# A change to a kernel

A Trainium2 kernel in raw Bass. Each change is traced through the code before it is run; then its result is given, and at the end why.

## The inputs

From the reference program:

~~~python
D_MODEL = 2048
BATCH = 1
SEQ = 256
DEPTH = 2
N_EVEN = (DEPTH + 1) // 2
N_ODD = DEPTH // 2
N_MEM = 256
RMS_EPS = 1e-6
D_FF = 4 * D_MODEL
DN_HEADS = 8
DN_HEAD_DIM = 128
DN_WIDTH = DN_HEADS * DN_HEAD_DIM
DN_CONV = 3
DN_CHUNK = 64
SC_WIDTH = D_MODEL - DN_WIDTH
SC_CONV = 3
EV_IN = 4 * DN_WIDTH + 4 * DN_HEADS + 3 * SC_WIDTH
EV_OUT = DN_WIDTH + SC_WIDTH
DSA_PATTERNS = ((128, 1), (512, 4), (2048, 16))
DSA_GROUPS = len(DSA_PATTERNS)
DSA_HEADS_PER_GROUP = 4
DSA_HEAD_DIM = 128
DSA_HEADS = DSA_GROUPS * DSA_HEADS_PER_GROUP
DSA_QKV = DSA_HEADS * DSA_HEAD_DIM
DSA_OUT = DSA_HEADS_PER_GROUP * DSA_HEAD_DIM
REL_BUCKETS = 32
REL_MAX_DIST = 1024
NEG_INF = -1e30
RW_HEADS = 8
RW_HEAD_DIM = 64
RW_WIDTH = RW_HEADS * RW_HEAD_DIM
RW_DECAY_LORA = 64
RW_AAA_LORA = 64
RW_GATE_LORA = 128
RW_SPLITS = (RW_WIDTH, RW_WIDTH, RW_WIDTH, RW_DECAY_LORA, RW_DECAY_LORA, RW_AAA_LORA, RW_AAA_LORA, RW_GATE_LORA)
RW_IN = sum(RW_SPLITS)
RW_GN_EPS = 64e-5
XA_HEADS = 4
~~~

The reference program's inputs, by name, type and shape:

~~~text
x: float32 [1, 256, 2048]
mem: float32 [1, 256, 2048]
rel_bias: float32 [32, 12]
norm_mix: float32 [2, 2048]
norm_xattn: float32 [2, 2048]
norm_mem: float32 [2, 2048]
norm_ffn: float32 [2, 2048]
xa_wq: float32 [2, 2048, 512]
xa_wk: float32 [2, 2048, 512]
xa_wv: float32 [2, 2048, 512]
xa_wo: float32 [2, 512, 2048]
xa_qn: float32 [2, 128]
xa_kn: float32 [2, 128]
ffn_w1: float32 [2, 2048, 8192]
ffn_w2: float32 [2, 8192, 2048]
ev_w_in: float32 [1, 2048, 7200]
ev_w_out: float32 [1, 2048, 2048]
dn_conv: float32 [1, 3072, 3]
dn_a_log: float32 [1, 2, 8]
dn_dt_bias: float32 [1, 2, 8]
dn_norm: float32 [1, 128]
sc_conv: float32 [1, 1024, 3]
od_w_in: float32 [1, 2048, 6528]
od_w_out: float32 [1, 1024, 2048]
ca_qn: float32 [1, 128]
ca_kn: float32 [1, 128]
rw_mu: float32 [1, 1920]
rw_w0: float32 [1, 2, 512]
rw_w2: float32 [1, 2, 64, 512]
rw_a0: float32 [1, 2, 512]
rw_a2: float32 [1, 2, 64, 512]
rw_g2: float32 [1, 128, 512]
rw_k_k: float32 [1, 512]
rw_k_a: float32 [1, 512]
rw_r_k: float32 [1, 8, 64]
rw_ln_w: float32 [1, 512]
rw_ln_b: float32 [1, 512]
~~~

## The kernel

This version passes the check below. Parts that the changes do not touch are left out, as marked.

~~~python
from contextlib import ExitStack
import concourse.bass as bass
from concourse import mybir
P = 128
D = 2048
S = 256
NT = S // P
KD = D // P
RAW = 4
SPLIT = 4
AHEAD = SPLIT
UNIT = 1024
# ... lines 13 to 35 left out
RW_F = RW_W // P
# ... lines 37 to 88 left out
def build(nc, x_in, mem_in, stream, small, wide, masks, bias_table, rel_bias, bias_line, bias_rows, x_out):
# ... lines 90 to 94 left out
    with ctx:
# ... lines 96 to 150 left out
        def R(at, *shape):
# ... lines 152 to 166 left out
        s_dve, s_act, s_pool = sem("s_dve"), sem("s_act"), sem("s_pool")
# ... lines 168 to 213 left out
        s_rc, s_rF, s_rRA, s_rbk, s_rM, s_rMAT, s_rbt, s_rBK, s_rz1, s_rz1s = (
            sem(n) for n in ("s_rc", "s_rF", "s_rRA", "s_rbk", "s_rM", "s_rMAT", "s_rbt", "s_rBK", "s_rz1", "s_rz1s"))
# ... lines 216 to 221 left out
        squares = W(8192, NT, D)
# ... lines 223 to 278 left out
        class Gemm:
# ... lines 280 to 296 left out
            def row_part(self, c, lhsT, first, last, k_tiles=KD, k_ready=None, after_unit=None, by_token=False):
                g = self.chunk0 + c
                acc = self.banks(c) if first == 0 else bank[2 * (g % 2):2 * (g % 2) + 2]
                for n in range(first, last):
# ... lines 301 to 306 left out
                    if (k % 2, t, j) == (0, 0, 0) or n == first:
# ... lines 308 to 409 left out
        def act_norm(act, name, hT_free, between=None):
# ... lines 411 to 413 left out
            nc.scalar.activation(squares[:, 0, :], x[:, 0, :], ACT.Square, accum_out=ss[:, 0:1]).then_inc(s_sq, 1)
# ... lines 415 to 417 left out
            if between:
                between()
            for b in range(8):
                act_hi_half(act, name, b, hT_hi)
        def dve_norm(dve, name, hT_free, between=None):
# ... lines 423 to 425 left out
            dve_step(nc.vector.tensor_tensor_reduce(out=squares[:, 1, :], in0=x[:, 1, :], in1=x[:, 1, :], scale=1.0,
# ... lines 427 to 435 left out
            if between:
                between()
# ... lines 438 to 837 left out
        def split_in_turn(write, eng, l, c, turn, last, which=range(8)):
# ... lines 839 to 905 left out
                            m = nc.vector.tensor_tensor(half, half, wide_bank(starts[name][0] + c, i)[:, 0:S], ADD)
                            if i % 2:
                                m.then_inc(taken, 1)
                        dve.wait_ge(s_uh, turn * 4 + (4 * FF_TURNS * l + c + 1))
                        nc.vector.tensor_tensor(u_lo[:, 4 * c:4 * c + 4, :].rearrange("p k s -> p (k s)"), usq[:, c],
                                                f32(u_hi[:, 4 * c:4 * c + 4, :].rearrange("p k s -> p (k s)")), SUB).then_inc(s_u, 1)
                        continue
                    banks, taken = chunk_banks(name, c)
                    halved = last and (l, c) == (1, 7)
                    if not halved:
                        dve.wait_ge(s_used, turn * FF_UNITS + chunk_done(name, c))
                    for t in range(NT):
                        if halved and t == 0:
                            dve.wait_ge(s_end, 1)
                        elif halved:
                            dve.wait_ge(s_used, turn * FF_UNITS + chunk_done(name, c))
                        cols = x[:, t, (c - 4) * 512:(c - 3) * 512]
                        nc.vector.scalar_tensor_tensor(out=cols, in0=banks[t][:, :], scalar=linv[:, t:t + 1], in1=cols,
                                                       op0=MULT, op1=ADD).then_inc(taken, 1)
            run_turns(dve, l, one_turn)
            next_lo[0] += FF_TURNS * FF_UNITS
            if l == 0:
                for b in range(6, 8):
                    dve_lo_half(dve, "mix1", b, hT_hi, hT_lo)
        SMALL, MASKS, HALF = 5, LEVELS - 1, P // 2
        HALVES = [slice(0, HALF), slice(HALF, P)]
        SIDES = [(HALVES[0], HALVES[1]), (HALVES[1], HALVES[0])]
        def side_of(ap, level, right):
            size = 1 << level
            if len(ap.shape) == 3:
                return ap.rearrange("p m (n two s) -> p m n two s", two=2, s=size)[:, :, :, int(right)]
            return ap.rearrange("p (n two s) -> p n two s", two=2, s=size)[:, :, int(right)]
        def level_mask(d, level):
            i = C["level"].start + (d * MASKS + level) * HALF
            return const[:, i:i + HALF].unsqueeze(1).broadcast_to([P, 4, HALF])
        def nth(group, level, d, first=0, count=LEVELS):
            return (group * count + level - first) * 2 + d + 1
        def iv_p_of(group, level, d):
            return nth(group, level, d, 1, LEVELS - 1)
        def act_inv_diag(act, group, AT, d):
            if group:
                act.wait_ge(iv_mt[d], group * MASKS)
            for rows in HALVES:
                m = nc.scalar.activation(iv_diag[rows, d], AT[rows, :, rows], ACT.Copy)
            m.then_inc(iv_a, 1)
        def pool_inv_mask(pool, group, views, level, d):
            MT = views[3]
            n = group * MASKS + level
            if n >= len(MT):
                before, its_level = divmod(n - len(MT), MASKS)
                pool.wait_ge(iv_p if its_level else iv_t,
                             iv_p_of(before, its_level, d) if its_level else nth(before, 0, d))
            if level == 0:
                pool.wait_ge(iv_a, 2 * group + d + 1)
            nc.gpsimd.tensor_tensor(MT[n % len(MT)][:, d], iv_diag[:, d], level_mask(d, level), MULT).then_inc(iv_mt[d], 1)
        def pe_inv_level(pe, group, views, AT, level, between):
            T, Tt, Pm, MT, _ = views
            for d in range(2):
                pe.wait_ge(iv_t, nth(group, level - 1, d))
                if level < MASKS:
                    pe.wait_ge(iv_mt[d], group * MASKS + level + 1)
                    mask = MT[(group * MASKS + level) % len(MT)]
                    for m in range(4):
                        for rows in HALVES:
                            i = nc.tensor.matmul(aux[d][rows, m * HALF:(m + 1) * HALF], lhsT=mask[rows, d, m, :],
                                                 rhs=T[rows, d, m, :], start=True, stop=True)
                else:
                    left, right = SIDES[d]
                    for m in range(4):
# ... lines 975 to 981 stand in the diff
                if level == MASKS:
                    left, right = SIDES[d]
                    for m in range(4):
# ... lines 985 to 990 stand in the diff
                    for j in range(2 if level == SMALL else 1):
                        for rows in HALVES:
                            lhsT, rhs = ((Tt[rows, d, m, :], side_of(Pm[rows, d, m], level, d == 1)),
                                         (Pm[rows, d, m, :], side_of(Tt[rows, d, m], level, d == 0)))[j]
                            at = (4 * j + m) * 32
# ... lines 996 to 1002 stand in the diff
                pe.wait_ge(s_rMAT, 4)
            if group == 0:
                pe.wait_ge(s_D, 2)
                pe.wait_ge(s_eg, 2)
            for level in range(1, LEVELS):
                pe_inv_level(pe, group, views, AT, level, between)
        def act_inv(act, group, views, between):
            _, Tt, Pm, _, Tf = views
            for level in range(1, LEVELS):
                for d in range(2):
                    act.wait_ge(iv_p, iv_p_of(group, level, d))
                    if iv_p_of(group, level, d) > 2:
                        act.wait_ge(iv_q, iv_p_of(group, level, d) - 2)
# ... lines 1016 to 1028 stand in the diff
            if group >= 2 and d == 0:
                dve.wait_ge(iv_f, group - 1)
            dve.wait_ge(iv_mt[d], group * MASKS + 1)
            eye = const[:, C["eye"]].unsqueeze(1).broadcast_to([P, 4, HALF])
            nc.vector.tensor_tensor(Tt[:, d], eye, MT[group * MASKS % len(MT)][:, d], SUB).then_inc(iv_tt, 1)
            dve.wait_ge(iv_tt, nth(group, 0, d, 0, SMALL))
            nc.vector.transpose(flat(T[:, d]), flat(Tt[:, d])).then_inc(iv_t, 1)
        def dve_inv(dve, group, views, between):
            T, Tt, Pm, MT, Tf = views
            flat = lambda v: v.rearrange("p m s -> p (m s)")
            for level in range(1, LEVELS):
                for d in range(2):
                    dve.wait_ge(iv_q, iv_p_of(group, level, d))
                    if level == MASKS:
                        left, right = SIDES[d]
                        nc.vector.tensor_scalar(Tf[left, d, :, right],
                                                aux[d][left, 2 * P:2 * P + 4 * HALF].rearrange("p (m n) -> p m n", n=HALF),
                                                -1.0, None, MULT).then_inc(iv_t, 1)
                        between(2 * level - 2 + d)
                        continue
                    for j, (dst, right) in enumerate(((T, d == 1), (Tt, d == 0))[:2 if level == SMALL else 1]):
                        v = side_of(dst[:, d], level, right)
                        got = aux[d][:, (2 + j) * P:(3 + j) * P].rearrange("p (m n s) -> p m n s", m=4, s=1 << level)
                        i = nc.vector.tensor_tensor(v, v, got, SUB)
                    i.then_inc(iv_t, 1)
                    if level < SMALL:
                        dve.wait_ge(iv_t, nth(group, level, d))
                        nc.vector.transpose(flat(Tt[:, d]), flat(T[:, d])).then_inc(iv_tt, 1)
                    between(2 * level - 2 + d)
        def pool_clear(Tf):
            return nc.gpsimd.memset(Tf, 0.0)
        dn_qT, dn_kT = W(0, DN_H, S), W(2048, DN_H, S)
        dn_k, dn_v = W(4096, NT, DN_W), W(6144, NT, DN_W)
        gate = W(8192, NT, DN_W)
        yscT = W(10240, 8, S)
        G = 12288
        stage = [W(G + 1032 * i, 4, S + 2) for i in range(2)]
        conv = [W(G + 2064 + 1024 * i, 4, S) for i in range(2)]
        cgate = W(G + 4112, 4, S)
        abT = W(17408, S)[0:32]
        dn_vT = W(6144, DN_H, S)
        sc_conv = W(G + 2048, 4, S)
        q_sq, k_sq = M(2048, NT, DN_H, P), M(0, NT, DN_H, P)
        dn_AT = [M(3072, 2, 4, P), W(G, 2, 4, P)]
        dn_Tt = [R(1024, 2, 4, P), W(G + 2048, 2, 4, P)]
        QKT = [M(2048, 2, 4, P), H(0, 2, 4, P)]
        Dm = M(0, 2, 4, P)
        qTg = [H(1024, 2, 2, P), H(1536, 2, 2, P)]
        eg = W(G + 3584, 2, 2, P)
        vb1, vb2, kd1, vn1, vn2, S1 = (H(2560 + 512 * i, 2, 2, P) for i in range(6))
        dn_inv = [(V(at, 2, 4, HALF), V(at + 512, 2, 4, HALF), W(G + 3072, 2, 4, HALF),
                   [W(G + 4096 + 512 * i, 2, 4, HALF) for i in range(4)] + [H(6144 + 512 * i, 2, 4, HALF) for i in range(2)], Tt)
                  for V, at, Tt in ((W, G + 1024, dn_Tt[0]), (H, 7168, dn_Tt[1]))]
        o_tok = W(6144, NT, DN_H, P)
        o_sq = H(5632, NT, 2, P)
        y_tok = W(G + 2048, NT, DN_H, P)
        def stat(at, n=32):
            return st[:, 128 + at:128 + at + n].rearrange("p (t n) -> p t n", t=NT)
        abv, beta, xb, ax, soft, decay_g = stat(0, 64), stat(64), stat(96), stat(128), stat(160), stat(192)
        ea = st[:, 128 + 224:128 + 240]
        cum, ecum = stat(240, 64), stat(304, 64)
        dn_ms, dn_sd, dn_rn = stat(368), stat(400), stat(432)
        rq = stat(464, 16)
        abk, nec, ncum = stat(480), stat(512), stat(544)
        kds = stat(0)
        o_ss, o_ms, o_sd, o_r = (st[:, 128 + 576 + 16 * i:128 + 592 + 16 * i] for i in range(4))
        FIRST = (0, 1)
        N_SC = 6
        decay_rows = W(17664, NT, 8, 16)
        def conv_w(name, tile, tap):
# ... lines 1099 to 1111 left out
        def pe_even(pe):
# ... lines 1113 to 1118 left out
                nc.tensor.matmul(out, lhsT=ab_hi[:, cols], rhs=hT_hi[:, k, :], start=k == 0, stop=False)
                nc.tensor.matmul(out, lhsT=ab_hi[:, cols], rhs=hT_lo[:, k, :], start=False, stop=False)
                m = nc.tensor.matmul(out, lhsT=ab_lo[:, cols], rhs=hT_hi[:, k, :], start=False, stop=k == KD - 1)
            m.then_inc(s_ab, 1)
            def turn_gates(u):
                if u == 3:
                    pe.wait_ge(s_abv, 1)
                    for t in range(NT):
                        m = nc.tensor.transpose(aux[1][:, 32 * t:32 * t + 32], abT[:, t * P:(t + 1) * P], ident[0:32, 0:32])
                    m.then_inc(s_ab, 1)
            qkv.column_chunk(1)
            qkv.column_chunk(2, after_unit=turn_gates)
            for c in range(3, 6):
                qkv.column_chunk(c)
            for c in range(2):
                Gemm(pe, "ev_gate").row_chunk(c, hT_tile, after_unit=lambda u, c=c: pe_delta_head(pe, c - 2, u))
            for c in range(N_SC):
                Gemm(pe, "ev_sc").column_chunk(c, after_unit=lambda u, c=c: pe_delta_head(pe, c, u))
            ev_out = Gemm(pe, "ev_out")
            def row_tile(k, t):
                return hT_tile((SC_TILE + DN_TILE)[k], t)
            def early_rows(first, last):
                ev_out.row_part(0, row_tile, first, last, k_ready=lambda k: pe.wait_ge(s_yT, SC_READY[k]))
            for hp in range(DN_GROUPS):
                def between(slot):
                    for step in range(5):
                        if hp and slot == DN_PE["tail"][step]:
                            pe_delta_tail(pe, hp - 1, step)
                    for d in range(2):
                        for piece in PIECES[d]:
                            if hp + 1 < DN_GROUPS and slot == DN_PE[piece][d]:
                                pe_delta_pre(pe, hp + 1, d, piece)
                    if slot == 20 or (slot == 23 and hp + 1 < DN_GROUPS):
                        pe.wait_ge(s_D, min(2 * hp + 4, 2 * DN_GROUPS))
                        pe_fill(bank[7], 4 if slot == 20 else 5)
                    elif slot == 23:
                        pe.wait_ge(s_os, DN_GROUPS - 1)
                        early_rows(0, 6)
                pe_inv(pe, hp, dn_inv[hp % 2], [dn_AT[hp % 2][:, d] for d in range(2)], between)
            for step in range(5):
                pe_delta_tail(pe, DN_GROUPS - 1, step)
                if step < 4:
                    early_rows(6 + EARLY_ROWS[step], 6 + EARLY_ROWS[step + 1])
            def turn_heads(u):
                if u > 1:
                    return
                pe.wait_ge(s_y, u + 1)
                for b in range(2 * u, 2 * u + 2):
                    for i in range(2):
                        for t in range(NT):
                            m = nc.tensor.transpose(aux[b][:, (2 * i + t) * P:(2 * i + t + 1) * P],
                                                    y_tok[:, t, 2 * b + i, :], ident)
                    m.then_inc(s_yt, 1)
            def first_chunks(out):
                half = KD // 2 * NT * 3
                early_rows(24, half)
                pe.wait_ge(s_os, DN_GROUPS)
                out.row_part(1, row_tile, 0, half, after_unit=turn_heads)
                out.row_part(0, row_tile, half, 2 * half, k_ready=lambda k: pe.wait_ge(s_yT, 5 + (k - KD // 2) // 2))
                out.row_part(1, row_tile, half, 2 * half)
                return 2
            pe_out_cross(pe, 0, "ev_out", KD, row_tile, first_chunks)
        EARLY_ROWS = (0, 4, 8, 14, 18)
        SC_READY = (1, 2, 2, 3, 3, 4, 4, 4)
        SC_TILE, DN_TILE = (4, 12, 13, 14, 15, 5, 6, 7), (0, 1, 2, 3, 8, 9, 10, 11)
        DN_GROUPS = 4
        OUT_BANK = (0, 0, 0, 2)
        def tail_bank(hp, n):
            return bank[n + (6 if hp + 1 == DN_GROUPS else 0)]
# ... lines 1188 to 1194 stand in the diff
            return {"cum": bank[cum_bank], "mask": bank[cum_bank + 1], "kk": bank[pair], "kq": bank[pair + 1]}
        def pe_delta_head(pe, c, u):
            if (c, u) == (-1, 0):
                pe.wait_ge(s_silu, 6)
                pe.wait_ge(s_abv, 2)
                pe_delta_turn(pe, dn_vT, 0)
            elif (c, u) == (0, 1):
                pe_delta_turn(pe, dn_kT, 4)
            elif (c, u) == (1, 1):
                pe_delta_turn(pe, dn_qT, 8)
            elif (c, u) == (2, 1):
                pe.wait_ge(s_g, 1)
                pe.wait_ge(s_kv_a, 12)
                for t in range(NT):
                    for kind, masks_ in enumerate(((1, 3), (2, 0))):
                        for d in range(2):
                            at = t * 32 + kind * 16 + 8 * d
                            m = nc.tensor.matmul(aux[1][:, at:at + 8], lhsT=const_of("causal", masks_[d]),
                                                 rhs=decay_g[:, t, 8 * d:8 * d + 8], start=True, stop=True)
                m.then_inc(s_head_pe, 1)
                for d in range(2):
                    for t in range(NT):
                        m = nc.tensor.matmul(aux[2][:, (2 * d + t) * P:(2 * d + t + 1) * P], lhsT=eightfold(decay_rows, t),
                                             rhs=const_of("causal", 2 * d + 1), start=True, stop=True)
                m.then_inc(s_head_pe, 1)
            elif (c, u) == (3, 1):
                pe.wait_ge(s_head_act, 1)
                for d in range(2):
                    for piece in ("cum", "mask"):
                        pe_delta_pre(pe, 0, d, piece)
            elif (c, u) == (4, 1):
                for piece in ("kk", "kq"):
                    pe_delta_pre(pe, 0, 0, piece)
        def pe_delta_turn(pe, src, before):
            for b in range(4):
                if before:
                    pe.wait_ge(s_kv_a, before - 3 + b)
                for t in range(NT):
                    for i in range(2):
                        m = nc.tensor.transpose(aux[b][:, (2 * t + i) * P:(2 * t + i + 1) * P],
                                                src[:, 2 * b + i, t * P:(t + 1) * P], ident)
                m.then_inc(s_kvt, 1)
        def pe_delta_pre(pe, hp, d, piece):
            out = pre_banks(hp, d)[piece]
            if hp == 0 and piece in ("kk", "kq"):
                pe.wait_ge(s_D, 2)
            elif piece in ("kk", "kq"):
                pe.wait_ge(s_AT, 2 * hp)
            elif hp == 1 and d == 0:
                pe.wait_ge(s_AT, 2)
            elif hp:
                pe.wait_ge(s_eg if piece == "cum" else s_D, 2 * hp + d)
            if hp == 1 and piece == "kk":
                wait_chunks_taken(pe, after("ev_sc"))
            if piece in ("cum", "mask"):
                pe.wait_ge(s_head_dve, 2)
                if piece == "mask":
                    nc.tensor.matmul(four(out), lhsT=eye_r[:, :], rhs=neg_r[:, d:d + 1, :].broadcast_to([P, 4, P]),
                                     start=True, stop=False)
                for i in range(2):
                    h = 2 * hp + i
                    own = pick[:, 8 * d + h:8 * d + h + 1].broadcast_to([P, P])
                    m = nc.tensor.matmul(out[:, i * S:(i + 1) * S], lhsT=own, rhs=rowsT[:, d, :], start=piece == "cum",
                                         stop=piece == "cum" or i == 1)
                m.then_inc(s_pre if piece == "cum" else s_mask, 1)
                return
            for i in range(2):
                h = 2 * hp + i
                for t in range(NT):
# ... lines 1264 to 1268 left out
        def pe_delta_tail(pe, hp, step):
# ... lines 1270 to 1304 left out
            else:
                pe.wait_ge(s_vn2s, hp + 1)
                pe.wait_ge(s_qtg, 2 * hp + 2)
                for t in range(NT):
                    d1, d2 = (0, 1) if t == 0 else (1, 0)
                    for i in range(2):
                        out = bank[OUT_BANK[hp]][:, (2 * t + i) * P:(2 * t + i + 1) * P]
                        qkt = QKT[hp % 2]
# ... lines 1313 to 1316 left out
        def take_turned(act, dst, first):
            act.wait_ge(s_kvt, first + 4)
# ... lines 1319 to 1322 left out
        def act_even(act):
# ... lines 1324 to 1399 left out
            for hp in range(DN_GROUPS):
                def between(slot):
                    for step in range(3):
                        if hp and slot == DN_ACT["tail"][step]:
                            act_delta_tail(act, hp - 1, (step,))
                    for d in range(2):
                        if hp + 1 < DN_GROUPS and slot == DN_ACT["pre"][d]:
                            act_delta_pre(act, hp + 1, d)
                        if hp + 1 < DN_GROUPS and slot == DN_ACT["diag"][d]:
                            act_delta_diag(act, hp + 1, d)
                    if hp + 1 == DN_GROUPS and slot == 6:
                        act_output_hi(act, 0)
                    if hp + 1 == DN_GROUPS and 7 <= slot < 7 + AHEAD:
                        act.wait_ge(s_o, DN_GROUPS - 1)
                        hi_upto(act, starts["ev_out"][1] + slot - 6)
                act_inv(act, hp, dn_inv[hp % 2], between)
# ... lines 1416 to 1479 left out
        def dve_even(dve):
# ... lines 1481 to 1574 left out
            for d in range(2):
                dve_inv_first(dve, 0, dn_inv[0], d)
            take_output(5)
            for hp in range(DN_GROUPS):
                def between(slot):
                    if hp and slot == DN_DVE["R"]:
                        dve_delta_R(dve, hp - 1)
                    if hp and slot == DN_DVE["out"]:
                        dve_delta_out(dve, hp - 1)
                    if hp and slot == DN_DVE["squares"]:
                        dve_delta_squares(dve, hp - 1)
                    for d in range(2):
                        if hp + 1 < DN_GROUPS and slot == DN_DVE["QKT"][d]:
                            dve_delta_QKT(dve, hp + 1, d)
                        if hp + 1 < DN_GROUPS and slot == DN_DVE["AT"][d]:
                            dve_delta_AT(dve, hp + 1, d)
                        if hp + 1 < DN_GROUPS and slot == DN_DVE["first"][d]:
                            dve_inv_first(dve, hp + 1, dn_inv[(hp + 1) % 2], d)
                    if hp + 1 == DN_GROUPS and 7 <= slot < 7 + AHEAD:
                        lo_upto(dve, starts["ev_out"][1] + slot - 6)
                    if hp + 1 == DN_GROUPS and slot == 8:
                        dve_output_lo(dve, 0)
                dve_inv(dve, hp, dn_inv[hp % 2], between)
# ... lines 1598 to 1624 left out
        def dve_delta_QKT(dve, hp, d):
            dve.wait_ge(s_kkq, hp + 1)
            dve.wait_ge(s_D, 2 * hp + d + 1)
            for m, t, j in each_of(hp, d):
                nc.vector.scalar_tensor_tensor(out=QKT[hp % 2][:, d, m], in0=pre_banks(hp, d)["kq"][:, m * P:(m + 1) * P],
# ... lines 1630 to 1724 left out
        osc = [W(16128, DSA_G, S), W(16896, DSA_G, S), R(6656, DSA_G, S)]
# ... lines 1726 to 2042 left out
        kn_wide = R(2048, NT * RW_H, RW_N)
# ... lines 2044 to 2046 left out
        wide_w = R(4096, 2560)
        w2, a2, g2, w0 = (wide_w[:, WD[n]] for n in ("w2", "a2", "g2", "w0"))
        rpr = W(16640, RW_F, S)
        MAT = [V(0, 2, 4, 4, P) for V in (R, H)]
        RA = [V(4096, 2, NT, 2, P) for V in (R, H)]
        btl, ktl = ([V(at, 2, NT, P) for V in (R, H)] for at in (5120, 5632))
        rw_Tt = [R(6144, 2, 4, P), W(11264, 2, 4, P)]
        Fx, BK = H(6144, 2, NT, 3, P), H(7680, 2, 2, P)
        rw_inv = [(V(at, 2, 4, HALF), V(at + 512, 2, 4, HALF), W(12288, 2, 4, HALF),
                   [W(13312 + 512 * i, 2, 4, HALF) for i in range(6)], Tt)
                  for V, at, Tt in ((R, 7168, rw_Tt[0]), (W, 10240, rw_Tt[1]))]
# ... lines 2058 to 2068 left out
        def pe_rwkv(pe):
# ... lines 2070 to 2117 left out
            for f in range(RW_F):
                def between(slot):
                    if f == 0 and slot in (3, 7):
                        pe.wait_ge(s_rMAT, 4)
                        pe_fill(bank[1], 7 if slot == 3 else 10)
                    if f == 0 and slot == 20:
                        pe.wait_ge(s_early_x, 2)
                    if slot == 20 or (f in (1, 2) and slot == 23):
                        pe_fill(bank[0], 4 if slot == 20 else 7)
                    if f == RW_F - 1 and slot == 23:
                        pe.wait_ge(s_rMAT, 8 * RW_F)
                        pe_early(pe, 2, 0, range(2))
                    if f == 0 and slot == RW_FIRST["bonus PE"]:
                        pe_rwkv_bonus(pe)
                    for step in range(6):
                        if f and slot == RW_PE["tail"][step]:
                            pe_rwkv_tail(pe, f - 1, step)
                    if f + 1 < RW_F and slot == RW_PE["cum"]:
                        pe_rwkv_cum(pe, f + 1)
                    for d in range(2):
                        if f + 1 < RW_F and slot == RW_PE["pairs"][d]:
                            pe_rwkv_pairs(pe, f + 1, d)
                pe_inv(pe, 4 + f, rw_inv[f % 2], [MAT[f % 2][:, d, :, 0, :] for d in range(2)], between)
# ... lines 2141 to 2183 left out
        def dve_early(dve, c, t):
            if (c, t) == (1, 1):
                dve.wait_ge(s_lo, starts["od_early"][1] + EARLY["od_early"])
            else:
                dve.wait_ge(s_early, c + t)
            cols = x[:, t, c * 512:(c + 1) * 512]
            nc.vector.tensor_tensor(cols, cols, early_bank(c, t)[:, :], ADD).then_inc(s_early_x, 1)
        RW_PE = {'tail': (0, 1, 4, 8, 9, 10), 'cum': 0, 'pairs': (15, 21)}
        RW_ACT = {'tail': (0, 0, 1, 4, 5), 'pre': (1, 4), 'diag': (9, 11)}
        RW_DVE = {'state': 1, 'out': 4, 'mean': 5, 'variance': 8, 'scales': 9, 'pre': (4, 5), 'pairs': (7, 7, 9, 9), 'first': (9, 11)}
# ... lines 2194 to 2298 left out
        FIRST_T = (0, 1)
        Y_BANK = (1, 1, 1, 2)
        def act_rwkv(act):
# ... lines 2302 to 2321 left out
            for f in range(RW_F):
                def between(slot):
                    for step in range(5):
                        if f and slot == RW_ACT["tail"][step]:
                            act_rwkv_tail(act, f - 1, step)
                    for d in range(2):
                        if f + 1 < RW_F and slot == RW_ACT["pre"][d]:
                            act_rwkv_pre(act, f + 1, d)
                        if f + 1 < RW_F and slot == RW_ACT["diag"][d]:
                            act_rwkv_diag(act, f + 1, d)
                    if f + 1 == RW_F and 7 <= slot < 7 + AHEAD:
                        act.wait_ge(s_o, 4 + RW_F - 1)
                        hi_upto(act, starts["od_out"][1] + slot - 6)
                    if f + 1 == RW_F and slot == 10:
                        act.wait_ge(s_oms, RW_F)
                        nc.scalar.activation(norm_of(gsd, 0, 3), norm_of(gms, 0, 3), ACT.Sqrt).then_inc(s_osd, 1)
                act_inv(act, 4 + f, rw_inv[f % 2], between)
            for step in range(5):
                act_rwkv_tail(act, RW_F - 1, step)
            act.wait_ge(s_o, 4 + RW_F)
            for b in range(2):
                nc.scalar.activation(hT_hi[:, 2 * b:2 * b + 2, :], ycT[:, 2 * b:2 * b + 2, :], ACT.Copy).then_inc(s_ysp, 1)
            for b in range(2):
                if b:
                    act.wait_ge(s_oms, RW_F + 1)
                    nc.scalar.activation(norm_of(gsd, 3, 1), norm_of(gms, 3, 1), ACT.Sqrt).then_inc(s_osd, 1)
                act.wait_ge(s_yt, b + 5)
                nc.scalar.activation(hT_hi[:, 4 + 2 * b:6 + 2 * b, :], aux[b][:, :].rearrange("p (h s) -> p h s", s=S),
                                     ACT.Copy).then_inc(s_ysp, 1)
            act_out_cross(act, 1, "od_out")
        def act_rwkv_pre(act, f, d):
            act.wait_ge(s_rc, 2 * f + d + 1)
            v = bank[6 + d][:, :].rearrange("p (t k s) -> p t k s", t=NT, k=2)
            nc.scalar.activation(Fx[:, d, :, 0:2, :], v, ACT.Exp, scale=-KAPPA)
            nc.scalar.activation(Fx[:, d, :, 2, :], v[:, :, 0, :], ACT.Exp, scale=KAPPA).then_inc(s_rF, 1)
        def act_rwkv_diag(act, f, d):
            act.wait_ge(s_rMAT, 8 * f + 4 * d + 4)
            act_inv_diag(act, 4 + f, MAT[f % 2][:, d, :, 0, :], d)
        def act_rwkv_tail(act, f, step):
            c4 = lambda v: v.rearrange("p d i e -> p (d i e)")
            if step == 0:
                act.wait_ge(s_rbt, f + 1)
                nc.scalar.activation(BK.rearrange("p d k c -> p (d k) c"), four(bank[0]), ACT.Copy).then_inc(s_rBK, 1)
            elif step == 1:
                act.wait_ge(s_rz1, f + 1)
                nc.scalar.activation(c4(Z1), bank[1][:, 0:256], ACT.Copy).then_inc(s_rz1s, 1)
            else:
                ready, src, dst, scale, done = ((s_vn1, 1, U1, -1.0, s_vn1s), (s_kS, 1, Z2, 1.0, s_R),
                                                (s_vn2, 0, U2, -1.0, s_vn2s))[step - 2]
                act.wait_ge(ready, f + 5)
                nc.scalar.activation(c4(dst), bank[src][:, 0:256], ACT.Copy, scale=scale).then_inc(done, 1)
        def dve_shift(dve, src, dst, tile0, n):
            for i in range(n):
                m = nc.vector.tensor_scalar(dst[:, i], src[:, i, 1:S + 1], mid_w[:, tile0 + i:tile0 + i + 1], None, MULT)
            dve_step(m)
            for at in (0, 2):
                for i in range(n):
                    m = nc.vector.scalar_tensor_tensor(out=dst[:, i], in0=src[:, i, at:at + S],
                                                       scalar=side_w[:, tile0 + i:tile0 + i + 1], in1=dst[:, i],
                                                       op0=MULT, op1=ADD)
                if at == 0:
                    dve_step(m)
            m.then_inc(s_rw, 1)
        def dve_rwkv(dve):
            dve.wait_ge(s_oyc, len(ITEMS))
            dve.wait_ge(s_tables, 48)
            w0v = w0.rearrange("p (d n) -> p d n", d=2)
            for d in range(2):
                for t in range(NT):
                    dve.wait_ge(s_rwm, 2 * d + t + 1)
                    nc.vector.tensor_tensor(lw[:, t, d, :], bank[4 + 2 * d + t][:, :], w0v[:, d], ADD).then_inc(s_rlw0, 1)
            for b in range(2):
                dve.wait_ge(s_kkm, b + 2)
                for i in range(2):
                    j = Q["rw_kk"].start + 2 * b + i
                    m = nc.vector.scalar_tensor_tensor(out=kkT[:, 2 * b + i, :], in0=krT[:, 2 * b + i, :], scalar=par[:, j:j + 1],
                                                       in1=bank[2 + b][:, i * S:(i + 1) * S], op0=MULT, op1=MULT)
                m.then_inc(s_kk, 1)
            dve_rwkv_keys(dve, 0)
            for b in range(2):
                dve.wait_ge(s_rvt, b + 1)
                nc.vector.tensor_copy(rv[:, :, 2 * b * P:(2 * b + 2) * P],
                                      bank[4 + b][:, :].rearrange("p (t n) -> p t n", t=NT)).then_inc(s_rv, 1)
# ... lines 2405 to 2416 stand in the diff
                        if f == 0 and slot == RW_FIRST["keys"][later - 1]:
                            dve_rwkv_keys(dve, later)
                    for step in range(2):
                        if f == 0 and slot == RW_FIRST["bonus"][step]:
                            dve_rwkv_bonus(dve, step)
                    if f == 0 and slot == 8:
# ... lines 2423 to 2437 stand in the diff
                        for half in range(2):
                            if f + 1 < RW_F and slot == RW_DVE["pairs"][2 * d + half]:
                                dve_rwkv_pairs(dve, f + 1, d, range(2 * half, 2 * half + 2))
                        if f + 1 < RW_F and slot == RW_DVE["first"][d]:
                            dve_inv_first(dve, 5 + f, rw_inv[(f + 1) % 2], d)
                    if f + 1 == RW_F and 7 <= slot < 6 + AHEAD:
                        lo_upto(dve, starts["od_out"][1] + slot - 6)
                dve_inv(dve, 4 + f, rw_inv[f % 2], between)
            dve_rwkv_state(dve, RW_F - 1)
            dve_rwkv_norm(dve, 0, 3, 2)
            dve_early(dve, 2, 0)
            for b in range(2):
                dve.wait_ge(s_ysp, b + 9)
                nc.vector.tensor_tensor(hT_lo[:, 2 * b:2 * b + 2, :], ycT[:, 2 * b:2 * b + 2, :],
                                        f32(hT_hi[:, 2 * b:2 * b + 2, :]), SUB).then_inc(s_yT, 1)
            dve_rwkv_out(dve, RW_F - 1)
            dve_rwkv_mean(dve, RW_F - 1)
            dve_rwkv_variance(dve, RW_F - 1)
            dve_early(dve, 2, 1)
            lo_upto(dve, starts["od_out"][1] + AHEAD)
            dve_rwkv_norm(dve, 3, 1, 3)
            for b in range(2):
                dve.wait_ge(s_ysp, b + 11)
                nc.vector.tensor_tensor(hT_lo[:, 4 + 2 * b:6 + 2 * b, :], aux[b][:, :].rearrange("p (h s) -> p h s", s=S),
                                        f32(hT_hi[:, 4 + 2 * b:6 + 2 * b, :]), SUB).then_inc(s_yT, 1)
            dve_out_cross(dve, 1, "od_out")
        def dve_rwkv_keys(dve, f):
            j = Q["rw_ka"].start + f
            for d in range(2):
                dve.wait_ge(s_ra, 2 * f + d + 1)
                m = nc.vector.tensor_scalar(kdT[:, d, f, :], aT[:, d, f, :], par[:, j:j + 1], one_ka[:, f:f + 1], MULT, ADD)
            dve_step(m)
            for d in range(2):
                m = nc.vector.tensor_tensor(kdT[:, d, f, :], kdT[:, d, f, :], krT[:, f, :], MULT)
            m.then_inc(s_kd, 1)
        def dve_rwkv_bonus(dve, step):
            if step == 0:
                dve.wait_ge(s_kd, RW_F)
                dve_step(nc.vector.tensor_tensor(rpr, kdT[:, 0], kdT[:, 1], ADD))
                for f in range(RW_F):
                    j = Q["rw_rk"].start + f
                    m = nc.vector.scalar_tensor_tensor(out=rpr[:, f, :], in0=rpr[:, f, :], scalar=par[:, j:j + 1],
                                                       in1=rT[:, f, :], op0=MULT, op1=MULT)
                m.then_inc(s_pr, 1)
            else:
                dve.wait_ge(s_prm, 1)
                nc.vector.tensor_copy(bon, bank[0][:, 0:16].rearrange("p (t h) -> p t h", t=NT)).then_inc(s_bon, 1)
        def dve_rwkv_pre(dve, f, d):
            dve.wait_ge(s_rF, 2 * f + d + 1)
            nc.vector.tensor_tensor(RA[f % 2][:, d, :, 0, :], f_cols(kkT, f), Fx[:, d, :, 1, :], MULT)
            nc.vector.tensor_tensor(RA[f % 2][:, d, :, 1, :], f_cols(rT, f), Fx[:, d, :, 0, :], MULT).then_inc(s_rRA, 1)
        def dve_rwkv_scales(dve, f):
            for d in range(2):
                t1, last, first = FIRST_T[d], (P - 1, 0)[d], (0, P - 1)[d]
                dve_step(nc.vector.reciprocal(sc0[:, d:d + 1], Fx[:, d, 1 - t1, 1, first:first + 1]))
                m = nc.vector.tensor_tensor(scl[f % 2][:, d:d + 1], sc0[:, d:d + 1], Fx[:, d, t1, 0, last:last + 1], MULT)
            dve_step(m)
        def dve_rwkv_pairs(dve, f, d, which):
            for n in which:
                m_ = (0, 2, 1, 3)[n]
                dve.wait_ge(s_rM, 8 * f + 4 * d + n + 1)
                i0 = C["causal"].start + 256 * d
                mask = const[:, i0:i0 + 256].unsqueeze(1).broadcast_to([P, 2, 256])
                nc.vector.tensor_tensor(MAT[f % 2][:, d, m_].rearrange("p (two k) s -> p two (k s)", two=2),
                                        pair_banks(f, d)[m_][:, :].rearrange("p (two k) -> p two k", two=2),
                                        mask, MULT).then_inc(s_rMAT, 1)
        def dve_rwkv_state(dve, f):
            dve.wait_ge(s_S, f + 5)
            for d in range(2):
# ... lines 2507 to 2567 left out
        def pool_odd(pool):
# ... lines 2569 to 2575 left out
            for f in range(RW_F):
                for d in range(2):
                    for level in range(2):
                        pool_inv_mask(pool, 4 + f, rw_inv[f % 2], level, d)
                for level in range(2, MASKS):
                    for d in range(2):
                        pool_inv_mask(pool, 4 + f, rw_inv[f % 2], level, d)
# ... lines 2583 to 2657 left out
    level = np.zeros((P, 2, LEVELS - 1, half), np.float32)
# ... lines 2659 to 2781 left out
~~~

## The check

Each version is built for the chip and then run in the instruction-level simulator with its race detector on. The run must end, and the outputs must be finite and agree with the reference within bounds. A version can fail by a data race, a semaphore race, a deadlock, NaN or inf, wrong values, a read of memory that it has not written, or a refusal by the build. The simulator fills memory that was never written with NaN and refuses most reads of bytes that still belong to an earlier tile.

## Change 1, to the kernel above

~~~diff
--- before.py
+++ after.py
@@ -975,7 +975,6 @@
                         i = nc.tensor.matmul(aux[d][right, m * HALF:(m + 1) * HALF], lhsT=AT[d][left, m, right],
                                              rhs=T[left, d, m, :], start=True, stop=True)
                 i.then_inc(iv_p, 1)
-            for d in range(2):
                 between(4 * level - 4 + d)
             for d in range(2):
                 pe.wait_ge(iv_ps, iv_p_of(group, level, d))
@@ -985,6 +984,7 @@
                         i = nc.tensor.matmul(aux[d][left, 2 * P + m * HALF:2 * P + (m + 1) * HALF], lhsT=Pm[right, d, m, :],
                                              rhs=Tt[right, d, m, :], start=True, stop=True)
                     i.then_inc(iv_q, 1)
+                    between(4 * level - 2 + d)
                     continue
                 pe.wait_ge(iv_tt, nth(group, level - 1, d, 0, SMALL))
                 for m in range(4):
@@ -996,7 +996,6 @@
                             out = aux[d][rows, 2 * P + at:2 * P + at + 32].rearrange("p (n s) -> p n s", s=1 << level)
                             i = nc.tensor.matmul(out, lhsT=lhsT, rhs=rhs, start=True, stop=True)
                 i.then_inc(iv_q, 1)
-            for d in range(2):
                 between(4 * level - 2 + d)
         def pe_inv(pe, group, views, AT, between):
             if group == 4:
@@ -1016,13 +1015,13 @@
                     rows = SIDES[d][1] if level == MASKS else slice(0, P)
                     nc.scalar.activation(Pm[rows, d], aux[d][rows, 0:4 * HALF].rearrange("p (m n) -> p m n", n=HALF),
                                          ACT.Copy).then_inc(iv_ps, 1)
+                    between(2 * level - 2 + d)
                     if level == MASKS and d:
                         for dd in range(2):
                             act.wait_ge(iv_t, nth(group, SMALL, dd))
                             for rows in HALVES:
                                 m = nc.scalar.activation(Tf[rows, dd, :, rows], Tt[rows, dd], ACT.Copy)
                         m.then_inc(iv_f, 1)
-                    between(2 * level - 2 + d)
         def dve_inv_first(dve, group, views, d):
             T, Tt, _, MT, _ = views
             flat = lambda v: v.rearrange("p m s -> p (m s)")
@@ -1188,7 +1187,7 @@
         PIECES = (("cum", "mask", "kk", "kq"), ("cum", "mask"))
         DN_PE = {'tail': (0, 1, 3, 7, 9), 'cum': (0, 13), 'mask': (2, 13), 'kk': (0,), 'kq': (10,)}
         DN_ACT = {'tail': (0, 1, 3), 'pre': (1, 7), 'diag': (9, 11)}
-        DN_DVE = {'R': 1, 'out': 3, 'squares': 5, 'QKT': (5, 8), 'AT': (7, 9), 'first': (9, 11)}
+        DN_DVE = {'R': 1, 'out': 3, 'squares': 10, 'QKT': (5, 8), 'AT': (7, 9), 'first': (9, 11)}
         def pre_banks(hp, d):
             cum_bank = 4 if hp == 0 and d == 1 else 6
             pair = 2 if hp else 6
@@ -2405,12 +2404,14 @@
             dve.wait_ge(s_kk, 2)
             for d in range(2):
                 dve_rwkv_pre(dve, 0, d)
+            dve_rwkv_pairs(dve, 0, 0, range(2))
+            dve_early(dve, 1, 0)
+            dve_rwkv_pairs(dve, 0, 0, range(2, 4))
+            dve_rwkv_pairs(dve, 0, 1, range(3))
+            dve_inv_first(dve, 4, rw_inv[0], 0)
+            dve_rwkv_pairs(dve, 0, 1, range(3, 4))
+            dve_inv_first(dve, 4, rw_inv[0], 1)
             dve_rwkv_scales(dve, 0)
-            dve_early(dve, 1, 0)
-            for d in range(2):
-                dve_rwkv_pairs(dve, 0, d, range(4))
-            for d in range(2):
-                dve_inv_first(dve, 4, rw_inv[0], d)
             for f in range(RW_F):
                 def between(slot):
                     for later in range(1, RW_F):
@@ -2423,15 +2424,15 @@
                         dve_early(dve, 1, 1)
                     if f and slot == RW_DVE["state"]:
                         dve_rwkv_state(dve, f - 1)
+                    for d in range(2):
+                        if f + 1 < RW_F and slot == RW_DVE["pre"][d if f == 0 else 0]:
+                            dve_rwkv_pre(dve, f + 1, d)
                     if f and slot == RW_DVE["out"]:
                         dve_rwkv_out(dve, f - 1)
                     if f and slot == RW_DVE["mean"]:
                         dve_rwkv_mean(dve, f - 1)
                     if f and slot == RW_DVE["variance"]:
                         dve_rwkv_variance(dve, f - 1)
-                    for d in range(2):
-                        if f + 1 < RW_F and slot == RW_DVE["pre"][d]:
-                            dve_rwkv_pre(dve, f + 1, d)
                     if f + 1 < RW_F and slot == RW_DVE["scales"]:
                         dve_rwkv_scales(dve, f + 1)
                     for d in range(2):
~~~

### Trace

1. Hunks in diff order.
- `pe_inv_level`, P stage: `between(4 * level - 4 + d)` moves inside the `d` loop, so slot 4L-4 precedes the d=1 P matmuls. It touches aux[0], aux[1] and iv_p.
- Q stage, level 6 branch: a `between` is added before `continue`.
- Q stage, other levels: `between(4 * level - 2 + d)` moves into the `d` loop (iv_q).
- `act_inv`: `between` moves before the Tf diagonal copies (iv_f).
- DN_DVE `squares` goes from slot 5 to slot 10 (o_sq, o_tok, statistics).
- `dve_rwkv` setup: pairs, early and inv_first are interleaved, and `dve_rwkv_scales(dve, 0)` moves from before them to after them (Fx, sc0, scl, MAT, Tt, s_rMAT, iv_tt, iv_t).
- `dve_rwkv` loop: pre moves before out, mean and variance. For f>0 both d use slot 4 (RA, Fx, s_rRA).

2. Slot arithmetic. SMALL is 5. HALF is 64, and level 6 is `MASKS` by its joining of the two halves, so LEVELS=7. PE slots run 0..23; ACT and DVE slots run 0..11. Every slot is still called once, level 6 included: slots 20 and 21 after P, 22 and 23 after Q. No slot is duplicated, because the level 6 branch continues past the other call.

3. Can an early PE slot wait for work that needs the d=1 matmul? The affected slots are 4L-4 (iv_p d=1 not yet issued) and 4L-2 (iv_q d=1 not yet issued). In DN these are 0, 2, 10 and 20.
- Slot 0 issues cum d=0 of the next group. Its wait is `s_AT, 2` for group 1 and `s_eg >= 2*hp` later, met by ACT's pre in the preceding group. kk waits for s_AT of the preceding group.
- Slot 2, mask, waits for an old s_D.
- Slot 10, kq, waits for `s_AT >= 2*hp`, also old. DVE slot 5 waits for s_kkq only after iv_q(3,1), which comes after PE slot 10.
- Slot 20 needs s_D from ACT slot 7, in level 4.
No cycle appears in the printed waits. The waits of DN tail step 0 are left out.

4. Same question for RWKV, slots 0, 4, 8, 10 and 20. Tail steps sit at 0, 1, 4, 8, 9, 10. By those positions, DVE `state` in slot 1 waits for s_S, and PE slot 4 needs only `iv_t` of level 1 d=0, incremented before DVE slot 1. ACT slot 4 waits for s_kS and follows iv_p(3,0), as does PE slot 8. ACT slot 5 waits for s_vn2 and PE slot 9 follows iv_p(3,1). Slot 10 follows iv_q(3,0); DVE out is in slot 4, after the same increment. No cycle is visible, though the PE tail's own lines are left out.

5. ACT slot 11 before iv_f. It holds diag d=1, which needs the d=1 AT or MAT from DVE slot 9. In that slot `dve_inv_first` for d=0 waits `iv_f, group - 1`. For group 2, run during group 1, that is iv_f>=1, raised at the end of group 0. It does not need the postponed increment. DVE slot 11 waits for iv_mt[1], fed by ACT slot 11 through iv_a, and again not by iv_f. Tt of group g is rewritten only at g+2 behind iv_f>=g+1. Closed.

6. Squares at slot 10. o_sq is H 5632..6143. With tile k of hT_lo at H(512k+256), consistent with the sizes, that is tile 11, hi and lo. PE at slot 23 of the last group calls `early_rows(0, 6)`: one k, tile 4, whose lo part is at 2304..2559. These do not overlap. PE's `pe.wait_ge(s_os, DN_GROUPS - 1)` is at slot 23, after iv_q(6,1); DVE slot 10 needs only iv_q(6,0). Even if squares raised s_os, it could be met there. The body of squares is left out.

7. Setup of RWKV: pairs and inv_first. inv_first(4,0) now runs before the last d=1 pair. It waits `iv_mt[0] >= 25`, and Pool needs iv_a>=9. ACT's diag d=0 needs `s_rMAT >= 4`, satisfied by the four d=0 pairs. Pool takes d=0 levels 0 and 1 first. The remaining pair gives s_rMAT 8, allowing diag d=1, then inv_first d=1. This closes without a cycle.

8. Is the late `dve_rwkv_scales(dve, 0)` still ordered before its input is overwritten? Reads for d=0, with FIRST_T[0]=0, first=0, last=127: `Fx[:, 0, 1, 1, 0]` in the reciprocal and `Fx[:, 0, 0, 0, 127]` in the multiply. Fx is one buffer, `H(6144, 2, NT, 3, P)`, with no f%2. The next write is ACT `act_rwkv_pre(act, 1, 0)` in ACT slot 1 of f=0: `nc.scalar.activation(Fx[:, d, :, 0:2, :], v, ACT.Exp, scale=-KAPPA)`. It covers both bytes read.

9. Which waits stand before that write? ACT waits iv_p(4,1,0), copies Pm, slot 0; then iv_p(4,1,1), copies, slot 1. The iv_q waits are for n-2, hence group 3's last level. iv_p(4,1,1) rests on `iv_t, nth(4, 0, 1)`, incremented by inv_first(4,1). That transpose used to come after scales; it now comes immediately before it. Its increment therefore says nothing about scales. The remaining wait is `s_rc >= 3`.

10. Could s_rc 3 carry the order? It comes from `pe_rwkv_cum(pe, 1)` in PE slot 0, whose body is left out. Slot 0 is now even before PE's P d=1. The first DVE handshake increment after scales is iv_t(4,1,0), and it requires iv_q(4,1,0), issued by PE after slots 0 and 1. PE slot 0 cannot wait for that without hanging. s_rMAT reaches 8, s_rRA 2 and s_early_x its first count before scales. Scales itself only ends in `dve_step`, and no printed PE or ACT wait is on s_dve. So no handshake through cum covers the reads, short of an unprinted direct wait on DVE's step semaphore.

11. Does timing or engine order help? The Trainium skill's overview says engines run in parallel and synchronize only through semaphores. DVE's in-order queue does not by itself order scales against ACT. The reads and the ACT write have no printed path. The d=1 part of Fx is overwritten in ACT slot 4, level 3, behind iv_t of level 1 which follows scales, so only d=0 is exposed. In the steady loop scales is in slot 9 and inv_first d=1 in slot 11, so later groups keep their order.

12. Pre before out. For f>0 DVE slot 4 waits s_rF for d=1, produced in ACT slot 4 after tail step 3. Neither depends on DVE finishing slot 4: ACT slot 4 follows iv_p(3,0), PE slot 8 supplies its s_kS. For f=0 slots 4 and 5 remain. Closed.

13. Ranking: the Fx overwrite against scales(0) is the only fault found, independent of the rearranged slots, and first met at the start of group 4. The slot moves show no deadlock. Residual doubt is the left-out wait list of cum. The forecast is a data race on Fx between DVE's reads and ACT's next Exp.

Verdict before the run: it fails with a data race (chance of passing: 22 in 100).

### Result

The version failed with a data race.

~~~text
RaceCondition: Single-core race (core 0)
WRITE(hwork_66) without proper synchronization with prior op READ(hwork_66) which is DVE instruction #1316, but this WRITE is only synchronized with DVE instructions through #1315.
Prior Instruction I-23097 : DVE Reciprocal out=[dt.float32@st_57_set+392:[[768, 128], [1, 1]]] in=[dt.float32@hwork_66_set+6656:[[8192, 128], [1, 1]]]  update:S[s_dve]++1
Current Instruction I-19792 : ACT Activation wait:S[s_rc]>=3 out=[dt.float32@hwork_66_set+6144:[[8192, 128], [384, 2], [1, 256]]] in=[dt.float32@bank6_set:[[512, 128], [1, 512]], 0, -0.6065306597126334, 0] func=ActivationFunctionType.Exp 
~~~

## Trying a fix

Steps 8 to 10 found it: DVE #1316, the Reciprocal on hwork_66+6656, opens `dve_rwkv_scales(dve, 0)`, while ACT's Exp at +6144 waits `s_rc` >= 3 and is covered only through #1315. The reads must precede `dve_inv_first(dve, 4, rw_inv[0], 1)`, whose `iv_t` already reaches ACT.

~~~diff
--- before.py
+++ after.py
@@ -2411,6 +2411,6 @@
             dve_inv_first(dve, 4, rw_inv[0], 0)
             dve_rwkv_pairs(dve, 0, 1, range(3, 4))
+            dve_rwkv_scales(dve, 0)
             dve_inv_first(dve, 4, rw_inv[0], 1)
-            dve_rwkv_scales(dve, 0)
             for f in range(RW_F):
                 def between(slot):
~~~

Both scale reads now precede the `iv_t` increment that PE needs for `iv_p` of level 1, d=1, which ACT awaits before slot 1, so they are ordered before the Exp. No count or buffer changes. The residual risk is a hidden race: `dve_rwkv_pre` now stands before `dve_rwkv_out`, and likely rewrites `RA` of the same parity while PE's last tail step may still read it. Chance of passing: 68 in 100.

The patched version failed with a data race.

~~~text
RaceCondition: Single-core race (core 0)
WRITE(rwork_67) without proper synchronization with prior op READ(rwork_67) which is PE instruction #10715, but this WRITE is only synchronized with PE instructions through #10705.
Prior Instruction I-12078 :  PE Matmult out=[dt.float32@bank1_set+128:[[512, 128], [1, 128]]] in=[dt.float32@work_68_set+17408:[[19200, 128], [1, 128]], dt.float32@rwork_67_set+4480:[[8192, 128], [1, 128]]] start_tensor_calc=True stop_tensor_calc=False tile_size=(128, 128) tile_position=(0, 0) 
Current Instruction I-23241 : DVE TensorTensor out=[dt.float32@rwork_67_set+4224:[[8192, 128], [256, 2], [1, 128]]] in=[dt.float32@work_68_set+9728:[[19200, 128], [1, 256]], dt.float32@hwork_66_set+6144:[[8192, 128], [384, 2], [1, 128]]] op=AluOpType.mult  update:S[s_rRA]++1
~~~

### A second try, on top of the first

The Fx race is gone; a second fault it hid now shows, which step 12 wrongly closed. Offset 4480 is 4096 + 256 + 128, `RA[0]` with d=0, t=1, k=1. PE #10715 reads it into bank 1, `Y_BANK` of f=0, likely tail step 5 in PE slot 10. The DVE write at 4224 is `dve_rwkv_pre(dve, 2, 0)` during f=1, in the same half, since `f % 2` repeats. DVE slot 4 waits for `iv_q` of level 3, d=0, which PE raises before slot 10, so PE is covered only through #10705. Formerly `dve_rwkv_out(dve, 0)` stood before this write. The change put it after. A repair can restore that order: `dve_rwkv_out` likely waits for the finished output. Only this order need be undone; both d can keep slot 4.

~~~diff
--- before.py
+++ after.py
@@ -2425,9 +2425,9 @@
                     if f and slot == RW_DVE["state"]:
                         dve_rwkv_state(dve, f - 1)
+                    if f and slot == RW_DVE["out"]:
+                        dve_rwkv_out(dve, f - 1)
                     for d in range(2):
                         if f + 1 < RW_F and slot == RW_DVE["pre"][d if f == 0 else 0]:
                             dve_rwkv_pre(dve, f + 1, d)
-                    if f and slot == RW_DVE["out"]:
-                        dve_rwkv_out(dve, f - 1)
                     if f and slot == RW_DVE["mean"]:
                         dve_rwkv_mean(dve, f - 1)
~~~

The old version wrote d=0 in slot 4 right after `dve_rwkv_out`, and it passed, so the wait inside that call likely covers the PE reads; d=1 now follows it too. PE slot 10 follows `iv_q` of level 3, d=0, and needs nothing from DVE slot 4, and ACT slots 4 and 5 follow `iv_p` of level 3, so no cycle appears. Another hidden fault, in the moved slots or in `squares`, remains possible. Chance of passing: 83 in 100.

The patched version passed the check.

The run confirms both reorderings together: neither race shows any more, and no further fault appears in this check; it was not run on a chip. The patch cures both faults. It gives up running pre before `dve_rwkv_out`, and running `dve_rwkv_scales(dve, 0)` after the second `dve_inv_first`. Pre still runs before mean and variance, and both d stay in slot 4 for f > 0. That the call waits for PE's last tail step, and that this step makes the `RA` read, remain guesses at left-out lines.

## Why change 1 failed

Two rules decide it. A write must be ordered after earlier reads of the same bytes, and the Trainium skill's overview says that engines run in parallel and synchronize only through semaphores. Of the raising engine's own work, a count covers only what stands before the increment in its own order.

For `Fx`, the starting kernel had scales before both `dve_inv_first` calls, so iv_t 58, raised by the second call's transpose, came after its reads. The patched version puts it before the second call alone, which is enough, because ACT's slot 1 follows iv_p of level 1, d=1.

For `RA`, the `iv_q` of level 3, d=0 comes before PE slot 10 in the starting kernel as well, so it never covered work in that slot. What stood between was `dve_rwkv_out(dve, f - 1)`, ahead of pre for both d; its wait is likely on PE's finished output.

A chip could therefore overwrite the factors before scales reads them, or `RA` while PE still reads it; not run.

The trace in hindsight. Steps 8 to 10 found the first race. Step 12 missed the second: it tested only for deadlock, not whether `RA[(f - 1) % 2]`, which pre for f+1 rewrites, is still read when pre runs before out. The second run showed that it is, so the ranking of step 13 was incomplete.

Step 3 is false in "Slot 2, mask, waits for an old s_D": for hp == 1, d == 0 the branch is `pe.wait_ge(s_AT, 2)`. The verdict does not rest on it.

The first message settles the doubt of step 10 about cum's body: no wait there covered scales. Steps 3, 4 and 6 leaned on left-out bodies, and step 6 guessed the place of hT_lo. The patched version passed with those slot moves and with `squares` in slot 10.

To carry over. When a read moves past an instruction whose increment starts another engine's chain, check whether that chain was what kept a later overwrite of the single buffer behind the read. When a write moves ahead of a call that waits, check whether that wait kept it behind another engine's reads of the same half of a double buffer.
